# A change to a kernel

A Trainium2 kernel in Tile. Each change is traced through the code before it is run; then its result is given, and at the end why.

## The inputs

From the reference program:

~~~python
D_MODEL = 1024
BATCH = 1
SEQ = 256
DEPTH = 2
N_MIXERS = 3
D_FF = 2816
N_SUB = 3
EPS = 1e-6
A_HEADS = 8
A_DK = D_MODEL // A_HEADS
A_DV = D_MODEL // A_HEADS
A_CHUNK = 64
B_HEADS = 8
B_DH = D_MODEL // (2 * B_HEADS)
B_ROT = B_DH // 4
ROPE_THETA = 500000.0
Q_BLOCK = 128
C_WIDTH = 3
N_A = (DEPTH + 2) // N_MIXERS
N_B = (DEPTH + 1) // N_MIXERS
N_C = DEPTH // N_MIXERS
kernel_name = "hybrid_hgrn2_diffattn_shortconv_macaron"
_drawn_inputs = setup_inputs
def setup_inputs(seed: int = 0) -> dict:
    key = jax.random.key(seed)
    ks = jax.random.split(key, 24)
    D, F = D_MODEL, D_FF
    sD, sF = D ** -0.5, F ** -0.5
    n = jax.random.normal
    return {
        "x": n(ks[0], (BATCH, SEQ, D), jnp.float32),
        "c": n(ks[1], (BATCH, D), jnp.float32),
        "positions": (jnp.arange(SEQ, dtype=jnp.int32)[None, :]
                      + jax.random.randint(ks[2], (BATCH, 1), 0, 4096, dtype=jnp.int32)),
        "ada_w": n(ks[3], (DEPTH, D, 3 * N_SUB * D), jnp.float32) * (0.2 * sD),
        "ada_b": n(ks[4], (DEPTH, 3 * N_SUB * D), jnp.float32) * 0.02,
        "norm_g": 1.0 + 0.02 * n(ks[5], (DEPTH, N_SUB, D), jnp.float32),
        "ffn_wi": n(ks[6], (DEPTH, 2, D, 2 * F), jnp.float32) * sD,
        "ffn_wo": n(ks[7], (DEPTH, 2, F, D), jnp.float32) * sF,
        "a_w_in": n(ks[8], (N_A, D, 4 * D), jnp.float32) * sD,
        "a_w_out": n(ks[9], (N_A, D, D), jnp.float32) * sD,
        "a_lb": 0.5 * n(ks[10], (N_A, D), jnp.float32),
        "a_onorm": 1.0 + 0.02 * n(ks[11], (N_A, A_DV), jnp.float32),
        "b_w_in": n(ks[12], (N_B, D, 3 * D), jnp.float32) * sD,
        "b_w_out": n(ks[13], (N_B, D, D), jnp.float32) * sD,
        "b_qk_g": 1.0 + 0.02 * n(ks[14], (N_B, 2, B_DH), jnp.float32),
        "b_lam": 0.1 * n(ks[15], (N_B, 4, B_DH), jnp.float32),
        "b_subln": 1.0 + 0.02 * n(ks[16], (N_B, 2 * B_DH), jnp.float32),
        "c_w_in": n(ks[17], (N_C, D, 3 * D), jnp.float32) * sD,
        "c_conv": n(ks[18], (N_C, C_WIDTH, D), jnp.float32) * (C_WIDTH ** -0.5),
        "c_w_out": n(ks[19], (N_C, D, D), jnp.float32) * sD,
    }
def setup_inputs(seed=0):
    import zlib
    import numpy as np
    out = dict(_drawn_inputs(seed))
    spreads = {}
    factors = {'a_onorm': 4.413, 'b_qk_g': 5.2, 'b_subln': 6.059}
    for name, (base, spread) in spreads.items():
        noise = np.random.default_rng([zlib.crc32(name.encode()), seed]).standard_normal(out[name].shape)
        drawn = base * np.exp(spread * noise) if base else spread * noise
        out[name] = __import__('jax').numpy.asarray(drawn.astype(out[name].dtype))
    for name, factor in factors.items():
        out[name] = (out[name] * factor).astype(out[name].dtype)
    return out
~~~

## The kernel

This version passes the check below. Parts that the changes do not touch are left out, as marked.

~~~python
import math
from contextlib import ExitStack
import numpy as np
import concourse.bass as bass
import concourse.tile as tile
from concourse import mybir
from concourse._compat import with_exitstack
F32 = mybir.dt.float32
F32R = mybir.dt.float32r
I32 = mybir.dt.int32
U32 = mybir.dt.uint32
AF = mybir.ActivationFunctionType
ALU = mybir.AluOpType
AX = mybir.AxisListType
P = 128
S = 256
D = 1024
KD = D // P
F = 2816
KF = F // P
H = 8
NSUB = 6
EPS = 1e-6
# ... lines 24 to 30 stand in the diff
WO_K = ((0, 8), (8, 8), (16, 6))
DH = 64
# ... lines 33 to 45 stand in the diff
def _constants():
    kc = np.zeros((P, NALL), np.float32)
    idx = np.arange(P)
    kc[:, C_ID:C_ID + P] = np.eye(P)
    def seg(m):
        a = np.zeros((P, P), np.float32)
        for t in range(P):
            b0 = t // (2 * m) * (2 * m)
            mid = b0 + m
            if t >= mid:
                a[mid:t + 1, t] = 1
            else:
                a[t + 1:mid, t] = 1
        return a
    a4 = seg(2)
    a4[:, idx % 4 < 2] *= -1
    mats = [a4] + [seg(m) for m in LEVELS]
    mats.append((idx[:, None] > idx[None, :]).astype(np.float32))
# ... lines 64 to 83 stand in the diff
    for i, m in enumerate(((s // 4 == t // 4) & (s <= t), lev(4), lev(8), lev(16) | lev(32) | lev(64))):
        kc[:, C_KM + i * P:C_KM + (i + 1) * P] = m
    return kc
V_NG = 0
V_AB = V_NG + NSUB * KD
V_LB = V_AB + NSUB * 3 * KD
V_ON = V_LB + KD
# ... lines 91 to 97 stand in the diff
    nc = tc.nc
    const = ctx.enter_context(tc.tile_pool(name="const", bufs=1))
    raws = ctx.enter_context(tc.tile_pool(name="raws", bufs=3))
    whl = ctx.enter_context(tc.tile_pool(name="whl", bufs=3))
    tmp = ctx.enter_context(tc.tile_pool(name="tmp", bufs=3))
    small = ctx.enter_context(tc.tile_pool(name="small", bufs=4))
    ps = ctx.enter_context(tc.tile_pool(name="ps", bufs=4, space=bass.MemoryType.PSUM))
    def mm_tile():
        return ps.tile([P, 512], F32, name="mm", tag="mm", bufs=5)
    def aux_tile():
        return ps.tile([P, 512], F32, name="aux", tag="aux", bufs=3)
    V, A, PE = nc.vector, nc.scalar, nc.tensor
    cact = const.tile([P, D], F32, name="cact")
    crow = raws.tile([1, D], F32, name="crow", tag="raw")
    nc.sync.dma_start(out=crow, in_=c_in.rearrange("(o k) -> o k", o=1))
    vec = const.tile([P, NVEC], F32, name="vec")
    nc.sync.dma_start(out=vec, in_=vecs)
    xT = const.tile([P, KD, S], F32, name="xT")
    kc = const.tile([P, NCONST], F32, name="kc")
    ones = const.tile([P, P], F32, name="ones")
    V.memset(ones, 1.0)
    for i in range(0, D, 512):
        cb = aux_tile()
        PE.matmul(cb, ones[0:1, :], crow[:, i:i + 512], start=True, stop=True)
        A.activation(out=cact[:, i:i + 512], in_=cb, func=AF.Silu)
    eps_t = const.tile([P, 1], F32, name="eps_t")
    V.memset(eps_t, EPS)
    one_t = const.tile([P, 1], F32, name="one_t")
    V.memset(one_t, 1.0)
    halfpi = const.tile([P, 1], F32, name="halfpi")
    V.memset(halfpi, math.pi / 2)
    ident = kc[:, C_ID:C_ID + P]
    mseg = const.tile([P, 8 * P], F32R, name="mseg")
    def load_mseg():
        mraw = raws.tile([P, 8 * P], F32, name="mraw", tag="raw")
        nc.sync.dma_start(out=mraw, in_=kc_in[:, C_M:])
        A.activation(out=mseg, in_=mraw, func=AF.Copy)
    xh = const.tile([P, KD, S + 2], F32R, name="xh")
    xl = const.tile([P, KD, S + 2], F32R, name="xl")
    V.memset(xh[:, :, S:S + 2].bitcast(F32), 0.0)
    V.memset(xl[:, :, S:S + 2].bitcast(F32), 0.0)
    hx = const.tile([P, KD, 2, S], F32R, name="hx")
    hh, hl = hx[:, :, 0], hx[:, :, 1]
    rstd = const.tile([P, S], F32, name="rstd")
    ss = const.tile([P, S], F32, name="ss")
    mod_a = {}
    sums = {}
    class Ada:
# ... lines 146 to 152 left out
        def dots(self):
            if (self.s, self.w) not in sums:
                sums[self.s, self.w] = small.tile([P, KD], F32, name="sums", tag=f"sums{self.w}", bufs=2)
            for d in range(self.n):
                V.tensor_tensor_reduce(out=self.raw[:, d], in0=self.raw[:, d], in1=cact, scale=1.0, scalar=0.0, op0=ALU.mult,
                                       op1=ALU.add, accum_out=sums[self.s, self.w][:, self.d0 + d:self.d0 + d + 1])
        def prep(self):
            self.dots()
            if self.d0 + self.n == KD:
                finish(self.s, self.w, slice(0, KD))
    def finish(s, w, ds):
        def vecs_of(name):
            if (name, s) not in mod_a:
                mod_a[name, s] = small.tile([P, KD], F32, name=name, tag=name, bufs=2)
# ... lines 167 to 169 left out
        bias = vec[:, V_AB + (s * 3 + w) * KD:V_AB + (s * 3 + w + 1) * KD]
        V.tensor_tensor(out=m[:, ds], in0=sm[:, ds], in1=bias[:, ds], op=ALU.add)
        if w == 1:
            a = vecs_of("mod_a")
            V.scalar_tensor_tensor(out=a[:, ds], in0=m[:, ds], scalar=1.0,
                                   in1=vec[:, V_NG + s * KD:V_NG + (s + 1) * KD][:, ds], op0=ALU.add, op1=ALU.mult)
        elif w == 2:
            g = vecs_of("mod_g")
            V.tensor_scalar(out=g[:, ds], in0=m[:, ds], scalar1=1.0, scalar2=1.0 if s % 3 == 1 else 0.5,
                            op0=ALU.add, op1=ALU.mult)
# ... lines 180 to 183 left out
    class W:
        def __init__(self, src, K, N):
            self.src, self.K, self.N = src, K, N
        def dma(self, pool=None):
            self.raw = (pool or raws).tile([P, self.K, self.N], F32, name="raw", tag="raw")
            nc.sync.dma_start(out=self.raw, in_=self.src)
        def prep(self):
            self.hi = whl.tile([P, self.K, self.N], F32R, name="whi", tag="whi")
            self.lo = whl.tile([P, self.K, self.N], F32R, name="wlo", tag="wlo")
# ... lines 193 to 206 left out
    def get(key):
        ensure(pos_of[key])
        return items[pos_of[key]]
    def plan():
        gate = [Ada(0, 2, k, 2) for k in range(0, KD, 2)]
        for s in range(NSUB):
# ... lines 213 to 251 left out
            for i, (key, w) in enumerate(ws):
                pos_of[key] = len(items)
                items.append(w)
                while put < na and put * lim < (i - skip) * na:
                    items.append(ahead[put])
# ... lines 257 to 259 left out
    def scaled_chunk(s, d, squares=True):
        a = mod_a["mod_a", s][:, d:d + 1]
        A.activation(out=xh[:, d, :S], in_=xT[:, d], func=AF.Copy, scale=a)
        V.scalar_tensor_tensor(out=xl[:, d, :S], in0=xT[:, d], scalar=a, in1=xh[:, d, :S].bitcast(F32),
                               op0=ALU.mult, op1=ALU.subtract)
        if squares:
            square_chunk(d)
    def square_chunk(d):
        if d == 0:
            A.activation(out=ss, in_=xT[:, d], func=AF.Square)
        else:
            sq = tmp.tile([P, S], F32, name="sq", tag="sq", bufs=2)
            A.activation(out=sq, in_=xT[:, d], func=AF.Square)
            V.tensor_tensor(out=ss, in0=ss, in1=sq, op=ALU.add)
    def shift_cols(s, ds=slice(0, KD)):
        mv = mod_a["mod0", s].rearrange("p (k o) -> p k o", o=1)[:, ds]
        hc, lc = xh[:, ds, S:S + 1], xl[:, ds, S:S + 1]
        V.tensor_copy(out=hc, in_=mv)
        V.tensor_tensor(out=lc, in0=mv, in1=hc.bitcast(F32), op=ALU.subtract)
    def inv_rms(out_t, sum_ps, n, w=S):
        fact(out=out_t, in_=sum_ps, func=AF.Ln, scale=1.0 / n, bias=eps_t)
        fact(out=out_t, in_=out_t, func=AF.Exp, scale=-0.5)
    def finish_norm():
        pm = aux_tile()
        PE.matmul(pm[:, :S], ones, ss, start=True, stop=True)
        inv_rms(rstd, pm[:, :S], D)
    tab, users = [], []
    def table(name):
        with ExitStack() as es:
            for u in users:
                es.enter_context(tc.issue_after(u))
            ins = A.preload_act_table_set(name)
# ... lines 292 to 294 left out
    def fact(**kw):
        with tc.issue_after(tab[0]):
            users.append(A.activation(**kw).ins)
    def mm3(acc, w, k, c0, rh, rl, start, stop):
        wh, wl = w.hi[:, k, c0:c0 + P], w.lo[:, k, c0:c0 + P]
        PE.matmul(acc, wh, rh, start=start, stop=False)
        PE.matmul(acc, wh, rl, start=False, stop=False)
        PE.matmul(acc, wl, rh, start=False, stop=stop)
    def mm2(acc, w, k, c0, x2, start, stop):
        wh, wl = w.hi[:, k, c0:c0 + P], w.lo[:, k, c0:c0 + P]
        both = x2.rearrange("p a s -> p (a s)")
        if not stop:
            PE.matmul(acc, wh, both, start=start, stop=False)
        PE.matmul(acc[:, :S], wl, x2[:, 0], start=False, stop=False)
        if stop:
            PE.matmul(acc, wh, both, start=start, stop=True)
    def joined(acc):
        t = tmp.tile([P, S], F32, name="post", tag="post", bufs=6)
        A.activation(out=t, in_=acc[:, S:], func=AF.Copy)
        V.tensor_tensor(out=t, in0=acc[:, :S], in1=t, op=ALU.add)
        return t
    def in_two(w, c):
        acc = mm_tile()
# ... lines 318 to 320 left out
    def in_tile(w, c0, lo=0, hi=KD, acc=None):
        acc = acc if acc is not None else mm_tile()
        for k in range(lo, hi):
            mm3(acc[:, :S + 2], w, k, c0, xh[:, k, :], xl[:, k, :], k == 0, k == KD - 1)
        return acc
    def in_first(s, keys):
        todo = [(w, c * P) for w in (get(k) for k in keys) for c in range(2)]
        acc = [in_tile(w, c0, 0, KD - 1) for w, c0 in todo[:2]]
# ... lines 329 to 334 left out
        return res
    def scaled(acc):
        c = small.tile([P, 1], F32, name="col", tag="col", bufs=8)
        V.tensor_copy(out=c, in_=acc[:, S:S + 1])
        t = tmp.tile([P, S], F32, name="post", tag="post", bufs=6)
        V.tensor_tensor(out=t, in0=acc[:, :S], in1=rstd, op=ALU.mult)
        return t, c
    def in_second(keys):
        return [scaled(in_tile(w, c * P)) for w in (get(k) for k in keys) for c in range(2)]
    def in_one(w, c, second=False):
        if second:
            return scaled(in_tile(w, c * P))
        acc = mm_tile()
# ... lines 348 to 362 stand in the diff
        return [in_two(w, c) for w in (get(k) for k in keys) for c in range(2)]
    def drive(filler, active):
        def turn():
            for th in list(active):
                if next(th, active) is active:
                    active.remove(th)
        for _ in filler:
            turn()
        while active:
            turn()
    def lag(n, gen):
        def run(*a):
            for _ in range(n):
                yield
            yield from gen(*a)
        return run
    def mixer_out(s, yh, yl, late):
        ws = [get((s, "out", d)) for d in range(2)]
        todo = [(w, c * P) for w in ws for c in range(2)]
        acc = []
        for w, c0 in todo:
            acc.append(mm_tile())
            for k in range(H - 2):
                mm3(acc[-1][:, :S], w, k, c0, yh[k], yl[k], k == 0, False)
                if k == H // 2 - 2:
                    yield
            yield
        while late:
            yield
        shift_cols(s + 1)
        for d in range(KD):
            if d < 4:
                for k in (H - 2, H - 1):
                    mm3(acc[d][:, :S], todo[d][0], k, todo[d][1], yh[k], yl[k], False, k == H - 1)
                residual(s, d, acc[d])
                continue
            w = get((s, "out", d // 2))
            t = mm_tile()
            for k in range(H):
                mm3(t[:, :S], w, k, (d % 2) * P, yh[k], yl[k], k == 0, k == H - 1)
            residual(s, d, t)
    def normed(s):
        for d in range(KD):
            t = tmp.tile([P, S], F32, name="hn", tag="hn", bufs=3)
            V.scalar_tensor_tensor(out=t, in0=xT[:, d], scalar=mod_a["mod_a", s][:, d:d + 1], in1=rstd,
                                   op0=ALU.mult, op1=ALU.mult)
            b = mod_a["mod0", s][:, d:d + 1]
            A.activation(out=hh[:, d], in_=t, func=AF.Identity, bias=b)
            V.scalar_tensor_tensor(out=hl[:, d], in0=t, scalar=b, in1=hh[:, d].bitcast(F32),
                                   op0=ALU.add, op1=ALU.subtract)
    def act(out_, src, func, **kw):
        ap, col = src
        if col is not None:
            kw["bias"] = col
        (fact if func == AF.Silu else A.activation)(out=out_, in_=ap, func=func, **kw)
    def residual(s, d, acc):
        V.scalar_tensor_tensor(out=xT[:, d], in0=acc[:, :S], scalar=mod_a["mod_g", s][:, d:d + 1], in1=xT[:, d],
                               op0=ALU.mult, op1=ALU.add)
# ... lines 421 to 424 left out
    def split(hi, lo, src):
        A.activation(out=hi, in_=src, func=AF.Copy)
        V.tensor_tensor(out=lo, in0=src, in1=hi.bitcast(F32), op=ALU.subtract)
    def out_product(s, ws_of, K, y2):
        for dp in range(4):
            acc = [mm_tile(), mm_tile()]
# ... lines 431 to 441 left out
    def ffn(s, first=None):
        with tc.tile_pool(name=f"ffn{s}", bufs=1, reuse_waits="tile") as fp:
            a2 = []
            for f2 in range(KF // 2):
                keys = [(s, "wi", f2, 0), (s, "wi", f2, 1)]
                if first:
                    t = [scaled(a) for a in first.pop(0)]
                    if not first:
                        normed(s)
                elif f2 > 1:
                    t = in_rest(s, keys)
                elif f2 == 1:
# ... lines 454 to 464 left out
                for c in range(2):
                    f = f2 * 2 + c
                    gs = tmp.tile([P, S], F32, name="gs", tag="gs")
                    act(gs, t[c], AF.Silu)
                    us = tmp.tile([P, S], F32, name="us", tag="us")
                    up, col = t[2 + c]
# ... lines 471 to 474 left out
                    a2.append(fp.tile([P, 2, S], F32R, name=f"a{f}"))
# ... lines 476 to 478 left out
    def hgrn2(s):
        with tc.tile_pool(name="hg", bufs=2, reuse_waits="tile") as hp, \
                tc.tile_pool(name="hgy", bufs=1, reuse_waits="tile") as yp:
# ... lines 482 to 492 left out
            yh = [yp.tile([P, S], F32R, name=f"yh{h}") for h in range(H)]
            yl = [yp.tile([P, S], F32R, name=f"yl{h}") for h in range(H)]
            def t2(name, n=2 * S, bufs=2):
                return hp.tile([P, n], F32, name=name, tag=name, bufs=bufs)
# ... lines 497 to 507 left out
            def fill():
                for p in range(4):
                    pre = in_first(s, [(s, "in", 0, 1), (s, "in", 0, 0)]) if p == 0 else None
# ... lines 511 to 513 left out
                    for st, key in ((1, "f"), (0, "q"), (3, "g")):
                        for c in range(2):
                            src, col = pre.pop(0) if pre else in_one(get((s, "in", p, st)), c, p == 0)
# ... lines 517 to 528 left out
                            yield
                    yield from in_values(get((s, "in", p, 2)), v)
                    table("silu_and_others")
                    fact(out=qg, in_=qg, func=AF.Silu)
                    table("natural_log_exp_and_others")
                    for c in range(2):
                        sl = slice(c * S, (c + 1) * S)
                        active.append(lag(STAG * c, core)(2 * p + c, qg[:, sl], k_[:, sl], lf[:, sl], v[:, :, c],
                                           qg[:, 2 * S + c * S:2 * S + (c + 1) * S]))
                yield from mixer_out(s, yh, yl, active)
            def core(h, q, k_, lf, v, g):
                tp = aux_tile()
                for t in range(2):
                    PE.transpose(tp[:, t * P:(t + 1) * P], lf[:, t * P:(t + 1) * P], ident)
                lh = hp.tile([P, S], F32R, name="lh")
                ll = hp.tile([P, S], F32R, name="ll")
                split(lh, ll, tp[:, :S])
                for _ in range(LAG_S):
                    yield
                E = hp.tile([P, 8, 2, P], F32, name="E")
                for t in range(2):
                    ga = aux_tile()
                    gb = aux_tile()
                    tl = slice(t * P, (t + 1) * P)
                    m6 = 4 * P + 2 * P
                    PE.matmul(ga, lh[:, tl], mseg[:, :4 * P], start=True, stop=False)
                    PE.matmul(ga, ll[:, tl], mseg[:, :4 * P], start=False, stop=True)
                    PE.matmul(gb[:, :2 * P], lh[:, tl], mseg[:, 4 * P:m6], start=True, stop=False)
                    PE.matmul(gb[:, :2 * P], ll[:, tl], mseg[:, 4 * P:m6], start=False, stop=True)
                    mw = mseg[:, m6 + t * P:m6 + (t + 1) * P]
                    PE.matmul(gb[:, 2 * P:3 * P], lh[:, tl], mw, start=False, stop=False, skip_group_check=True)
                    PE.matmul(gb[:, 2 * P:3 * P], ll[:, tl], mw, start=False, stop=True, skip_group_check=True)
                    fact(out=E[:, 1:5, t, :], in_=ga.rearrange("p (a b) -> p a b", b=P), func=AF.Exp)
                    fact(out=E[:, 0, t, :], in_=ga[:, :P], func=AF.Exp, scale=-1.0)
                    fact(out=E[:, 5:8, t, :], in_=gb[:, :3 * P].rearrange("p (a b) -> p a b", b=P), func=AF.Exp)
                    yield
                q2, k2 = q.rearrange("p (a b) -> p a b", b=P), k_.rearrange("p (a b) -> p a b", b=P)
                V.tensor_tensor(out=E[:, 0], in0=E[:, 0], in1=k2, op=ALU.mult)
                V.tensor_tensor(out=E[:, 1], in0=E[:, 1], in1=q2, op=ALU.mult)
                for i, m in enumerate(LEVELS):
# ... lines 569 to 571 left out
                    V.tensor_tensor(out=ev[:, :, 1], in0=ev[:, :, 1], in1=qv[:, :, 1], op=ALU.mult)
                    V.tensor_tensor(out=ev[:, :, 0], in0=ev[:, :, 0], in1=kv[:, :, 0], op=ALU.mult)
                V.tensor_tensor(out=E[:, 7, 0], in0=E[:, 7, 0], in1=k2[:, 0], op=ALU.mult)
                V.tensor_tensor(out=E[:, 7, 1], in0=E[:, 7, 1], in1=q2[:, 1], op=ALU.mult)
                for _ in range(LAG_H):
                    yield
                att = hp.tile([P, 2, P], F32, name="att")
                nc.gpsimd.memset(att, 0.0)
                pa, pb = aux_tile(), aux_tile()
                for li in range(4):
                    pp = pa if li < 2 else pb
                    o0 = (li % 2) * S
                    for t in range(2):
                        kk = E[:, 0, t] if li == 0 else E[:, 1 + li, t]
                        qq = E[:, 1, t] if li == 0 else E[:, 1 + li, t]
                        PE.matmul(pp[:, o0 + t * P:o0 + (t + 1) * P], kk, qq, start=True, stop=True)
                for t in range(2):
                    o0 = S + t * P
                    PE.matmul(pb[0:64, o0 + 64:o0 + 128], E[:, 6, t, 0:64], E[:, 6, t, 64:128], start=True, stop=True)
                    for b in (0, 64):
                        PE.matmul(pb[b:b + 32, o0 + b + 32:o0 + b + 64], E[:, 5, t, b:b + 32],
                                  E[:, 5, t, b + 32:b + 64], start=True, stop=True, tile_position=(0, b))
                for li in range(4):
                    pp = pa if li < 2 else pb
                    mask = kc[:, C_KM + li * P:C_KM + (li + 1) * P].bitcast(U32)
                    V.copy_predicated(att, mask.rearrange("p (o b) -> p o b", o=1).broadcast_to([P, 2, P]), pp[:, (li % 2) * S:(li % 2 + 1) * S].rearrange("p (a b) -> p a b", b=P))
                po = aux_tile()
                px = po[:, S:S + P]
                PE.matmul(px, E[:, 7, 0], E[:, 7, 1], start=True, stop=True)
                ax = hp.tile([P, P], F32, name="ax")
                A.activation(out=ax, in_=px, func=AF.Copy)
                for _ in range(LAG_O):
                    yield
                PE.matmul(po[:, :P], v[:, 0], att[:, 0], start=True, stop=True)
                PE.matmul(po[:, P:S], v[:, 0], ax, start=True, stop=False)
                PE.matmul(po[:, P:S], v[:, 1], att[:, 1], start=False, stop=True)
                sq = tmp.tile([P, S], F32, name="sqo", tag="gs")
                A.activation(out=sq, in_=po[:, :S], func=AF.Square)
                for _ in range(LAG_N):
                    yield
                pn = aux_tile()
                PE.matmul(pn[:, :S], ones, sq, start=True, stop=True)
                rs = tmp.tile([P, S], F32, name="rso", tag="us")
                inv_rms(rs, pn[:, :S], P)
                V.scalar_tensor_tensor(out=rs, in0=po[:, :S], scalar=vec[:, V_ON:V_ON + 1], in1=rs,
                                       op0=ALU.mult, op1=ALU.mult)
                V.tensor_tensor(out=rs, in0=rs, in1=g, op=ALU.mult)
                split(yh[h], yl[h], rs)
# ... lines 620 to 635 stand in the diff
        rest = 2 * math.pi
        for i in range(7):
            part = rest
            if i < 6:
                e = math.floor(math.log2(rest))
                q = 2.0 ** (e - 5)
                part = math.floor(rest / q) * q
                rest -= part
            V.scalar_tensor_tensor(out=ang, in0=kk, scalar=-part, in1=ang, op0=ALU.mult, op1=ALU.add)
        pif = float(np.nextafter(np.float32(math.pi), np.float32(0)))
# ... lines 646 to 662 stand in the diff
            lv = lp.rearrange("p (a b) d -> p a b d", b=2)
            V.tensor_tensor(out=pr, in0=lv[:, :, 0], in1=lv[:, :, 1], op=ALU.mult)
            dots = yp.tile([P, 2], F32, name="dots")
            V.tensor_reduce(out=dots, in_=pr, axis=AX.X, op=ALU.add)
            fact(out=dots, in_=dots, func=AF.Exp)
            nlam = yp.tile([P, 1], F32, name="nlam")
            V.scalar_tensor_tensor(out=nlam, in0=dots[:, 1:2], scalar=-LAMBDA_INIT, in1=dots[:, 0:1],
                                   op0=ALU.add, op1=ALU.subtract)
            slg = yp.tile([P, 1], F32, name="slg")
            V.tensor_scalar(out=slg, in0=vec[:, V_SL:V_SL + 1], scalar1=1.0 - LAMBDA_INIT, scalar2=None, op0=ALU.mult)
            yh = [yp.tile([P, S], F32R, name=f"byh{h}") for h in range(H)]
            yl = [yp.tile([P, S], F32R, name=f"byl{h}") for h in range(H)]
            scale = DH ** -0.5
            def fill():
# ... lines 677 to 738 stand in the diff
                for b in range(2):
                    for o, n, i in segs:
                        j = 2 * i + b
                        fact(out=sc[:, b, o:o + n], in_=sc[:, b, o:o + n], func=AF.Exp, scale=scale,
                                     bias=mx[:, j:j + 1], accum_out=sm[:, j:j + 1])
                V.reciprocal(sm, sm)
                sv = sm.rearrange("p (i b) -> p i b", b=2)
                V.tensor_scalar(out=sv[:, :, 1], in0=sv[:, :, 1], scalar1=nlam, scalar2=None, op0=ALU.mult)
                for o, n, i in segs:
                    A.activation(out=sc[:, 1, o:o + n], in_=sc[:, 1, o:o + n], func=AF.Copy, scale=sm[:, 2 * i + 1:2 * i + 2])
                    V.scalar_tensor_tensor(out=sc[:, 0, o:o + n], in0=sc[:, 0, o:o + n], scalar=sm[:, 2 * i:2 * i + 1],
# ... lines 750 to 755 stand in the diff
                aT = hp.tile([P, 3, P], F32, name="aT")
# ... lines 757 to 774 stand in the diff
        table("natural_log_exp_and_others")
        with tc.tile_pool(name="st", bufs=4, reuse_waits="tile") as st:
            xs = st.tile([P, KD, S + 2], F32, name="xs", bufs=1)
            V.memset(xs[:, :, S:S + 2], 0.0)
            n0 = len(START)
            units = [it for it in items[:n0] if isinstance(it, W)]
            xv = xT_in.rearrange("(k p) t -> p k t", p=P)
            todo = [(w, c * P) for w in units for c in range(2)]
            pm = aux_tile()
            acc = [mm_tile() if i < 5 else aux_tile() for i in range(8)]
            def load(to):
                while done_dma[0] <= to:
                    it = items[done_dma[0]]
                    it.dma(st) if it in units else it.dma()
# ... lines 789 to 792 left out
            def squares():
                for k in range(KD):
                    sq = tmp.tile([P, S], F32, name="sq", tag="sq", bufs=2)
                    A.activation(out=sq, in_=xT[:, k], func=AF.Square)
                    PE.matmul(pm[:, :S], ones, sq, start=k == 0, stop=k == KD - 1)
                inv_rms(rstd, pm[:, :S], D)
            seen, kdone = [], [0]
            def products(w, k):
                for (u, c0), t in zip(todo, acc):
                    if u is w:
                        PE.matmul(t[:, :S + 2], w.raw[:, k, c0:c0 + P], xs[:, k], start=k == 0, stop=k == KD - 1)
            for i, it in enumerate(items[:n0]):
                load(i + LD)
                if it in units:
                    for k in range(kdone[0]):
                        products(it, k)
                    seen.append(it)
                    continue
                it.dots()
                ds = slice(it.d0, it.d0 + it.n)
                finish(0, it.w, ds)
                if it.w == 1:
                    for k in range(it.d0, it.d0 + it.n):
                        A.activation(out=xs[:, k, :S], in_=xT[:, k], func=AF.Copy, scale=mod_a["mod_a", 0][:, k:k + 1])
                else:
                    V.tensor_copy(out=xs[:, ds, S:S + 1], in_=mod_a["mod0", 0].rearrange("p (k o) -> p k o", o=1)[:, ds])
                    for k in range(it.d0, it.d0 + it.n):
                        for w in seen:
                            products(w, k)
                    kdone[0] = it.d0 + it.n
                    if it.d0 == 0:
                        squares()
# ... lines 825 to 831 stand in the diff
            ffn(s, first if s == 0 else None)
        elif s == 1:
            hgrn2(s)
        else:
            diff_attention(s)
        if s == 0:
            load_mseg()
def kernel(**inputs):
    import concourse.bacc as _bacc
    import concourse.tile as _tile
    from concourse.bass_utils import run_bass_kernel_spmd as _run
# ... lines 843 to 858 stand in the diff
    def units(w):
        w = w.reshape(*w.shape[:-2], w.shape[-2] // P, P, w.shape[-1] // 256, 256)
        return np.ascontiguousarray(np.moveaxis(w, -2, -4).swapaxes(-2, -3))
    ada = g["ada_w"].transpose(0, 2, 1).reshape(2, -1, 2, P, D)
    arrays["ada_w"] = np.ascontiguousarray(ada.swapaxes(2, 3))
    for n in ("ffn_wi", "ffn_wo", "a_w_in", "a_w_out", "b_w_in", "b_w_out"):
        arrays[n] = units(g[n])
    arrays = {f"in_{n}_dram": a for n, a in arrays.items()}
    nc = _bacc.Bacc("TRN2", target_bir_lowering=False, num_devices=1)
    args = [nc.dram_tensor(n, a.shape, mybir.dt.from_np(a.dtype), kind="ExternalInput").ap() for n, a in arrays.items()]
    args.append(nc.dram_tensor("out_0_dram", (D, S), F32, kind="ExternalOutput").ap())
    with _tile.TileContext(nc) as tc:
        trunk(tc, *args)
    r = _run(nc, [arrays], core_ids=[0])
    got = np.asarray(r.results[0]["out_0_dram"])
    return np.ascontiguousarray(got.T).reshape(1, S, D)
~~~

## The check

Each version is built for the chip and then run in the instruction-level simulator with its race detector on. The run must end, and the outputs must be finite and agree with the reference within bounds. A version can fail by a data race, a semaphore race, a deadlock, NaN or inf, wrong values, a read of memory that it has not written, or a refusal by the build. The simulator fills memory that was never written with NaN and refuses most reads of bytes that still belong to an earlier tile. Tile gives a tile its slot at its first write; tiles of one tag take their slots in the order in which the code first writes them, while other ready work may be reordered; a deadlock over slots is found when the kernel is built.

## Change 1, to the kernel above

~~~diff
--- before.py
+++ after.py
@@ -24,7 +24,7 @@
 LF_MIN = -40.0
 NEG = -1.0e30
 START = ((1, 0, 2), (0, 0, 2), None, None, (1, 2, 2), (0, 2, 2), None, (1, 4, 2), (0, 4, 2), None, (1, 6, 2), (0, 6, 1), (0, 7, 1))
-LAG_H, LAG_A, LAG_Q, STAG = 0, 3, 1, 1
+LAG_H, LAG_A, LAG_Q, STAG = 0, 3, 2, 1
 LAG_S, LAG_O, LAG_N, STAGA = 1, 1, 1, 1
 LAMBDA_INIT = 0.8 - 0.6 * math.exp(-0.3 * 1)
 ROT = 16
@@ -33,13 +33,9 @@
 B_ORDER = ((0, 1), (0, 0), (1, 1), (0, 2), (1, 0), (1, 2), (2, 1), (2, 0), (2, 2), (3, 1), (3, 0), (3, 2))
 LEVELS = (4, 8, 16, 32, 64)
 C_ID = 0
-C_BONE = C_ID + P
-C_PERM = C_BONE + P
-C_MASK = C_PERM + P
+C_MASK = C_ID + P
 C_INVF = C_MASK + 3 * P
-C_SIGN = C_INVF + 1
-C_HALF = C_SIGN + 1
-C_KM = C_HALF + 2
+C_KM = C_INVF + ROT // 2
 C_M = C_KM + 4 * P
 NCONST = C_M
 NALL = C_M + 8 * P
@@ -64,20 +60,10 @@
     mats.append((idx[:, None] <= idx[None, :]).astype(np.float32))
     for i, a in enumerate(mats):
         kc[:, C_M + i * P:C_M + (i + 1) * P] = a
-    kc[:, C_BONE:C_BONE + P] = idx[:, None] // DH == idx[None, :] // DH
-    inv = (np.float32(500000.0) ** (-np.arange(0, ROT, 2, dtype=np.float32) / np.float32(ROT))).astype(np.float32)
-    for p in range(P):
-        r = p % DH
-        if r < ROT:
-            partner = p + ROT // 2 if r < ROT // 2 else p - ROT // 2
-            kc[partner, C_PERM + p] = 1
-            kc[p, C_INVF] = inv[r % (ROT // 2)]
-            kc[p, C_SIGN] = -1 if r < ROT // 2 else 1
+    kc[:, C_INVF:C_INVF + ROT // 2] = np.float32(500000.0) ** (-np.arange(0, ROT, 2, dtype=np.float32) / np.float32(ROT))
     tri = np.where(idx[:, None] >= idx[None, :], 0, NEG).astype(np.float32)
     kc[:, C_MASK:C_MASK + P] = tri
     kc[:, C_MASK + 2 * P:C_MASK + 3 * P] = tri
-    kc[:DH, C_HALF] = 1
-    kc[DH:, C_HALF + 1] = 1
     s, t = idx[:, None], idx[None, :]
     def lev(m):
         return (s // (2 * m) == t // (2 * m)) & (s % (2 * m) < m) & (t % (2 * m) >= m)
@@ -91,7 +77,9 @@
 V_QG = V_ON + 1
 V_KG = V_QG + 1
 V_SL = V_KG + 1
-NVEC = V_SL + 1
+V_RQ = V_SL + 1
+V_RK = V_RQ + ROT
+NVEC = V_RK + ROT
 @with_exitstack
 def trunk(ctx: ExitStack, tc, xT_in, c_in, vecs, positions, lam_in, kc_in, ada_w, ffn_wi, ffn_wo,
           a_w_in, a_w_out, b_w_in, b_w_out, out):
@@ -348,15 +336,17 @@
         for k in range(KD):
             mm3(acc[:, :S], w, k, c * P, hh[:, k], hl[:, k], k == 0, k == KD - 1)
         return acc[:, :S], None
+    def rows_tile(w, t, acc):
+        tl = slice(t * P, (t + 1) * P)
+        for k in range(KD):
+            xh_, xl_, wh, wl = hh[:, k, tl], hl[:, k, tl], w.hi[:, k], w.lo[:, k]
+            PE.matmul(acc, xh_, wh, start=k == 0, stop=False)
+            PE.matmul(acc, xl_, wh, start=False, stop=False)
+            PE.matmul(acc, xh_, wl, start=False, stop=k == KD - 1)
     def in_values(w, v):
         for t in range(2):
-            tl = slice(t * P, (t + 1) * P)
             acc = mm_tile()
-            for k in range(KD):
-                xh_, xl_, wh, wl = hh[:, k, tl], hl[:, k, tl], w.hi[:, k], w.lo[:, k]
-                PE.matmul(acc[:, :2 * P], xh_, wh, start=k == 0, stop=False)
-                PE.matmul(acc[:, :2 * P], xl_, wh, start=False, stop=False)
-                PE.matmul(acc[:, :2 * P], xh_, wl, start=False, stop=k == KD - 1)
+            rows_tile(w, t, acc[:, :2 * P])
             A.activation(out=v[:, t], in_=acc[:, :2 * P].rearrange("p (c b) -> p c b", b=P), func=AF.Copy)
             yield
     def in_rest(s, keys):
@@ -620,16 +610,17 @@
             active = []
             drive(fill(), active)
     def rope_tables():
-        n = [0]
-        def t(dt=F32):
-            n[0] += 1
-            return tmp.tile([P, S], dt, name="rt", tag="us" if n[0] % 2 else "gs")
-        pi = t(I32)
-        nc.sync.dma_start(out=pi, in_=positions.partition_broadcast(P))
-        ang = tmp.tile([P, S], F32, name="ang", tag="hn", bufs=3)
-        kk = tmp.tile([P, S], F32, name="kk", tag="hn", bufs=3)
-        V.tensor_copy(out=ang, in_=pi)
-        V.tensor_scalar(out=ang, in0=ang, scalar1=kc[:, C_INVF:C_INVF + 1], scalar2=None, op0=ALU.mult)
+        def t(name, shape, dt=F32):
+            return small.tile([P] + shape, dt, name=name, tag=name, bufs=1)
+        def spread(ap, shape):
+            return ap.broadcast_to([P] + shape)
+        half = ROT // 2
+        pi, pf = t("pi", [2], I32), t("pf", [2])
+        nc.sync.dma_start(out=pi, in_=positions)
+        ang, kk = t("ang", [2, half]), t("kk", [2, half])
+        V.tensor_copy(out=pf, in_=pi)
+        V.tensor_tensor(out=ang, in0=spread(pf.rearrange("p (a o) -> p a o", o=1), [2, half]),
+                        in1=spread(kc[:, C_INVF:C_INVF + half].rearrange("p (o f) -> p o f", o=1), [2, half]), op=ALU.mult)
         magic = float(np.float32(1.5 * 2 ** 23))
         V.tensor_scalar(out=kk, in0=ang, scalar1=1.0 / (2 * math.pi), scalar2=magic, op0=ALU.mult, op1=ALU.add)
         V.tensor_scalar(out=kk, in0=kk, scalar1=-magic, scalar2=None, op0=ALU.add)
@@ -646,17 +637,21 @@
         V.tensor_scalar(out=ang, in0=ang, scalar1=pif, scalar2=-pif, op0=ALU.min, op1=ALU.max)
         yield
         table("trig_and_small")
-        sn = const.tile([P, S], F32, name="sn")
-        cs = const.tile([P, S], F32, name="cs")
-        fact(out=sn, in_=ang, func=AF.Sin)
-        V.tensor_scalar(out=sn, in0=sn, scalar1=kc[:, C_SIGN:C_SIGN + 1], scalar2=None, op0=ALU.mult)
+        sn, cs = t("sn", [2, 2, half]), t("cs", [2, half])
+        fact(out=sn[:, :, 0], in_=ang, func=AF.Sin)
+        V.tensor_scalar(out=sn[:, :, 1], in0=sn[:, :, 0], scalar1=-1.0, scalar2=None, op0=ALU.mult)
         fact(out=cs, in_=ang, func=AF.Abs)
         fact(out=cs, in_=cs, func=AF.Sin, scale=-1.0, bias=halfpi)
-        rope[:] = cs, sn
+        for key, v0 in (("q", V_RQ), ("k", V_RK)):
+            gain = spread(vec[:, v0:v0 + ROT].rearrange("p (o u f) -> p o u f", o=1, f=half), [2, 2, half])
+            tc_, ts = const.tile([P, 2, 2, half], F32, name="rc" + key), const.tile([P, 2, 2, half], F32, name="rs" + key)
+            V.tensor_tensor(out=tc_, in0=spread(cs.rearrange("p a (o f) -> p a o f", o=1), [2, 2, half]), in1=gain, op=ALU.mult)
+            V.tensor_tensor(out=ts, in0=sn, in1=gain, op=ALU.mult)
+            rope[key] = [spread(x.rearrange("p a u f -> p a (u f)").rearrange("p a (o r) -> p a o r", o=1), [2, 4, ROT])
+                         for x in (tc_, ts)]
     def diff_attention(s):
         with tc.tile_pool(name="at", bufs=2, reuse_waits="tile") as hp, \
                 tc.tile_pool(name="aty", bufs=1, reuse_waits="tile") as yp:
-            cs, sn = rope
             lp = yp.tile([P, 4, DH], F32, name="lp")
             nc.sync.dma_start(out=lp, in_=lam_in.partition_broadcast(P))
             pr = yp.tile([P, 2, DH], F32, name="pr")
@@ -677,62 +672,92 @@
                 pre = in_first(s, [(s, "in", 0, 1), (s, "in", 0, 0)])
                 rs = [{} for _ in range(4)]
                 for n, (p, st) in enumerate(B_ORDER):
-                    r = rs[p]
+                    r, w = rs[p], get((s, "in", p, st))
                     if st == 2:
-                        r["v"] = hp.tile([P, 2, 2, P], F32, name="bv")
-                        yield from in_values(get((s, "in", p, 2)), r["v"])
+                        v = hp.tile([P, 2, 2, P], F32, name="bv")
+                        yield from in_values(w, v)
+                        r["v"] = v
+                        continue
+                    src = []
+                    if n < 2:
+                        src, pre = pre[:2], pre[2:]
+                        yield
+                    elif n == 2:
+                        for c in range(2):
+                            src.append(in_one(w, c, True))
+                            yield
+                    else:
+                        acc = mm_tile()
+                        for t in range(2):
+                            rows_tile(w, t, acc[:, t * S:(t + 1) * S])
+                            yield
+                        src = acc
+                    active.append(prep_qk(src, r, "k" if st else "q"))
+                    if not st:
                         for c in range(2):
                             active.append(lag(STAGA * c, core)(2 * p + c, r, c))
-                        continue
-                    for c in range(2):
-                        src = pre.pop(0) if pre else in_one(get((s, "in", p, st)), c, n == 2)
-                        active.append(prep_qk(src, r, "k" if st else "q", c))
-                        yield
                 yield from mixer_out(s, yh, yl, active)
-            def prep_qk(src, r, key, c):
-                t = hp.tile([P, S], F32, name="t" + key, tag="t" + key, bufs=2)
+            def prep_qk(src, r, key):
+                if isinstance(src, list):
+                    acc = aux_tile()
+                    rows = []
+                    for c, (ap, col) in enumerate(src):
+                        x = tmp.tile([P, S], F32, name="xq", tag="us")
+                        A.activation(out=x, in_=ap, func=AF.Identity, bias=col)
+                        rows.append(x)
+                    yield
+                    for c, x in enumerate(rows):
+                        for t in range(2):
+                            PE.transpose(acc[:, t * S + c * P:t * S + (c + 1) * P], x[:, t * P:(t + 1) * P], ident)
+                else:
+                    acc = src
+                sq = hp.tile([P, 2 * S], F32, name="bsq")
+                A.activation(out=sq, in_=acc, func=AF.Square)
+                ss8 = hp.tile([P, 8], F32, name="ss8")
+                V.tensor_reduce(out=ss8, in_=sq.rearrange("p (a d) -> p a d", d=DH), axis=AX.X, op=ALU.add)
+                inv_rms(ss8, ss8, DH)
+                n = hp.tile([P, 8, DH], F32, name="bn")
+                V.tensor_tensor(out=n, in0=acc.rearrange("p (a d) -> p a d", d=DH),
+                                in1=ss8.rearrange("p (a o) -> p a o", o=1).broadcast_to([P, 8, DH]), op=ALU.mult)
+                tc_, ts = rope[key]
+                half = ROT // 2
+                xr = n.rearrange("p (t g) d -> p t g d", g=4)[:, :, :, :ROT]
+                ca = hp.tile([P, 2, 4, ROT], F32, name="ca")
+                sa = hp.tile([P, 2, 4, ROT], F32, name="sa")
+                V.tensor_tensor(out=ca, in0=xr, in1=tc_, op=ALU.mult)
+                V.tensor_tensor(out=sa, in0=xr, in1=ts, op=ALU.mult)
+                for u in range(2):
+                    V.tensor_tensor(out=xr[:, :, :, u * half:(u + 1) * half], in0=ca[:, :, :, u * half:(u + 1) * half],
+                                    in1=sa[:, :, :, (1 - u) * half:(2 - u) * half], op=ALU.add)
+                for _ in range(LAG_Q):
+                    yield
+                tp = aux_tile()
+                nv = n.rearrange("p (t c b) d -> p t c (b d)", c=2, b=2)
+                for c in range(2):
+                    for t in range(2):
+                        PE.transpose(tp[:, c * S + t * P:c * S + (t + 1) * P], nv[:, t, c], ident)
+                o = hp.tile([P, 2, S], F32, name="b" + key)
                 gcol = vec[:, (V_QG if key == "q" else V_KG):(V_QG if key == "q" else V_KG) + 1]
-                sq = tmp.tile([P, S], F32, name="bsq", tag="gs")
-                act(sq, src, AF.Square)
-                ap, col = src
-                if col is None:
-                    A.activation(out=t, in_=ap, func=AF.Copy, scale=gcol)
-                else:
-                    V.tensor_scalar(out=t, in0=ap, scalar1=col, scalar2=gcol, op0=ALU.add, op1=ALU.mult)
-                for _ in range(LAG_Q):
-                    yield
-                pp = aux_tile()
-                PE.matmul(pp[:, S:], kc[:, C_BONE:C_BONE + P], sq, start=True, stop=True)
-                PE.matmul(pp[:, :S], kc[:, C_PERM:C_PERM + P], t, start=True, stop=True)
-                rs = tmp.tile([P, S], F32, name="brs", tag="us")
-                inv_rms(rs, pp[:, S:], DH)
-                u = hp.tile([P, S], F32, name="u" + key)
-                V.tensor_tensor(out=u, in0=pp[:, :S], in1=sn, op=ALU.mult)
-                V.tensor_tensor(out=t, in0=t, in1=cs, op=ALU.mult)
-                V.tensor_tensor(out=u, in0=u, in1=t, op=ALU.add)
-                if key == "q":
-                    o = hp.tile([P, S], F32, name="bq", bufs=4)
-                    V.tensor_tensor(out=o, in0=u, in1=rs, op=ALU.mult)
-                    r["q", c] = o
-                else:
-                    V.tensor_tensor(out=u, in0=u, in1=rs, op=ALU.mult)
-                    for b in range(2):
-                        z = hp.tile([P, S], F32, name=f"kz{b}", bufs=4)
-                        A.activation(out=z, in_=u, func=AF.Copy, scale=kc[:, C_HALF + b:C_HALF + b + 1])
-                        r["k", c, b] = z
+                A.activation(out=o.rearrange("p c t -> p (c t)"), in_=tp, func=AF.Copy, scale=gcol)
+                r[key] = o
             def core(h, r, c):
-                q, v = r["q", c], r["v"][:, :, c]
+                while "q" not in r:
+                    yield
+                yield
+                q, k = r["q"][:, c], r["k"][:, c]
                 segs = ((0, P, 0), (P, 2 * P, 1))
                 sc = hp.tile([P, 2, 3 * P], F32, name="sc")
                 mx = small.tile([P, 4], F32, name="mx", tag="mx")
                 sm = small.tile([P, 4], F32, name="sm", tag="sm")
+                pt = [aux_tile(), aux_tile()]
+                hs = [slice(b * DH, (b + 1) * DH) for b in range(2)]
                 for b in range(2):
-                    pt = aux_tile()
-                    kz = r["k", c, b]
-                    PE.matmul(pt[:, :P], q[:, :P], kz[:, :P], start=True, stop=True)
-                    PE.matmul(pt[:, P:3 * P], q[:, P:], kz, start=True, stop=True)
+                    PE.matmul(pt[b][:, :P], q[hs[b], :P], k[hs[b], :P], start=True, stop=True)
+                for b in range(2):
+                    PE.matmul(pt[b][:, P:3 * P], q[hs[b], P:], k[hs[b], :], start=True, stop=True)
+                for b in range(2):
                     for o, n, i in segs:
-                        V.tensor_tensor_reduce(out=sc[:, b, o:o + n], in0=pt[:, o:o + n],
+                        V.tensor_tensor_reduce(out=sc[:, b, o:o + n], in0=pt[b][:, o:o + n],
                                                in1=kc[:, C_MASK + o:C_MASK + o + n], scale=1.0, scalar=-3.0e38,
                                                op0=ALU.add, op1=ALU.max, accum_out=mx[:, 2 * i + b:2 * i + b + 1])
                 V.tensor_scalar(out=mx, in0=mx, scalar1=-scale, scalar2=None, op0=ALU.mult)
@@ -750,6 +775,9 @@
                                            in1=sc[:, 1, o:o + n], op0=ALU.mult, op1=ALU.add)
                 for _ in range(LAG_A):
                     yield
+                while "v" not in r:
+                    yield
+                v = r["v"][:, :, c]
                 tp = aux_tile()
                 for i in range(3):
                     PE.transpose(tp[:, i * P:(i + 1) * P], sc[:, 0, i * P:(i + 1) * P], ident)
@@ -757,18 +785,25 @@
                 A.activation(out=aT.rearrange("p a b -> p (a b)"), in_=tp[:, :3 * P], func=AF.Copy)
                 yield
                 po = aux_tile()
-                PE.matmul(po[:, :P], v[:, 0], aT[:, 0], start=True, stop=True)
-                PE.matmul(po[:, P:S], v[:, 0], aT[:, 1], start=True, stop=False)
-                PE.matmul(po[:, P:S], v[:, 1], aT[:, 2], start=False, stop=True)
+                PE.matmul(po[:, :P], aT[:, 0], v[:, 0], start=True, stop=True)
+                PE.matmul(po[:, P:S], aT[:, 1], v[:, 0], start=True, stop=False)
+                PE.matmul(po[:, P:S], aT[:, 2], v[:, 1], start=False, stop=True)
                 sq = tmp.tile([P, S], F32, name="asq", tag="gs")
                 A.activation(out=sq, in_=po[:, :S], func=AF.Square)
+                so = hp.tile([P, 2], F32, name="so")
+                V.tensor_reduce(out=so, in_=sq.rearrange("p (a d) -> p a d", d=P), axis=AX.X, op=ALU.add)
+                inv_rms(so, so, P)
+                on = tmp.tile([P, S], F32, name="on", tag="us")
+                for t in range(2):
+                    A.activation(out=on[:, t * P:(t + 1) * P], in_=po[:, t * P:(t + 1) * P], func=AF.Copy, scale=so[:, t:t + 1])
+                yield
                 yield
                 pn = aux_tile()
-                PE.matmul(pn[:, :S], ones, sq, start=True, stop=True)
-                rs = tmp.tile([P, S], F32, name="ars", tag="us")
-                inv_rms(rs, pn[:, :S], P)
-                V.scalar_tensor_tensor(out=rs, in0=po[:, :S], scalar=slg, in1=rs, op0=ALU.mult, op1=ALU.mult)
-                split(yh[h], yl[h], rs)
+                for t in range(2):
+                    PE.transpose(pn[:, t * P:(t + 1) * P], on[:, t * P:(t + 1) * P], ident)
+                A.activation(out=yh[h], in_=pn[:, :S], func=AF.Copy, scale=slg)
+                V.scalar_tensor_tensor(out=yl[h], in0=pn[:, :S], scalar=slg, in1=yh[h].bitcast(F32),
+                                       op0=ALU.mult, op1=ALU.subtract)
             active = []
             drive(fill(), active)
     def start():
@@ -825,7 +860,7 @@
             done_prep[0] = n0
             nc.sync.dma_start(out=kc, in_=kc_in[:, :NCONST])
         return [acc[:4], acc[4:]]
-    rope = []
+    rope = {}
     first = start()
     for s in range(NSUB):
         if s % 3 != 1:
@@ -843,16 +878,18 @@
     g = {k: np.asarray(v) for k, v in inputs.items()}
     def cols(a):
         return np.ascontiguousarray(a.reshape(-1, P).T)
+    def still(a):
+        return cols(np.concatenate([np.ones(ROT, np.float32), a[ROT:]] * 2))
     kc = _constants()
     vecs = np.concatenate([
         cols(g["norm_g"]), cols(g["ada_b"]), cols(g["a_lb"]), cols(g["a_onorm"]),
-        cols(np.concatenate([g["b_qk_g"][0, 0]] * 2)), cols(np.concatenate([g["b_qk_g"][0, 1]] * 2)),
-        cols(g["b_subln"])], axis=1)
+        still(g["b_qk_g"][0, 0]), still(g["b_qk_g"][0, 1]), cols(g["b_subln"]),
+        np.tile(g["b_qk_g"][0, 0, :ROT], (P, 1)), np.tile(g["b_qk_g"][0, 1, :ROT], (P, 1))], axis=1)
     arrays = {
         "xT": np.ascontiguousarray(g["x"][0].T),
         "c": np.ascontiguousarray(g["c"][0]),
         "vecs": np.ascontiguousarray(vecs),
-        "positions": np.ascontiguousarray(g["positions"][0]),
+        "positions": cols(g["positions"][0]),
         "lam": np.ascontiguousarray(g["b_lam"][0]),
         "kc": kc,
     }
~~~

### Trace

1. Hunks in order.
 - Constants: `LAG_Q` goes from 1 to 2. `C_BONE`, `C_PERM`, `C_SIGN` and `C_HALF` go. `C_INVF` becomes 8 columns. `V_RQ` and `V_RK` add 16 `vec` columns each.
 - `rows_tile` is split out of `in_values`, with the output slice as an argument.
 - `rope_tables`: [P,2,8] tiles from `small`, four const tables, and a dict `rope`.
 - `fill`: q and k are built in row layout. For n>=3 one mm tile holds both token blocks. `prep_qk` takes both heads, and the cores are appended with q instead of after v.
 - `prep_qk`: transposes, square, reduce, normalise, rotate, then transposes back into `bq`/`bk`.
 - `core`: waits on `"q"` and `"v"`, runs 64-row products into two aux tiles, makes a row-layout output, yields twice, then transposes and writes `yh`/`yl`.
 - Host: `still`, tiled gains, and `positions` as [128,2].

2. Rope shapes. `cols(positions)` on 256 values gives [128,2], where column a holds token a*128+p, which matches `pi` [P,2]. `ang` is [P,2,8]. `sn[:, :, 0]` is +sin and `sn[:, :, 1]` is -sin. For u=0 the sum takes `sa[..., half:]` = x2·(-sin)·g2, so out1 = x1·cos·g1 - x2·sin·g2. For u=1 it adds x1·sin·g1. That is the rotation with the gain folded in, and `still` puts ones on the first 16 rows so the gain is not applied twice. The values agree.

3. Is the in-place update of `xr` safe? `ca` and `sa` are both complete before `xr` is overwritten, and each is a separate tile. This closes on `V.tensor_tensor(out=sa, in0=xr, ...)` preceding the u loop.

4. PSUM groups. `rows_tile(w, t, acc[:, t*S:(t+1)*S])` gives t=0 a finished group before t=1 starts. The PSUM page says start clears bits and not data, so the first half keeps its sums. In `core`, b=0 uses row tile 0 into `pt[0]` and b=1 uses row tile 64 into `pt[1]`. These are two live aux tiles and so two banks, hence no row-tile conflict within a bank. `pt[b][:, P:3 * P]` reuses the same row tile as its neighbour in that bank. Each Vector op has only one PSUM input.

5. Turns of `drive` for the attention layer. Every fill yield is one turn. n0 gives T1; n1 gives T2; n2 (list, two `in_one`) gives T3-T4; n3 (v0) T5-T6; n4 (q1) T7-T8; n5 (v1) T9-T10; n6 (k2) T11-T12; n7 (q2) T13-T14; n8 (v2) T15-T16; n9 (k3) T17-T18; n10 (q3) T19-T20; n11 (v3) T21-T22. `mixer_out` starts straight after T22.

6. First trip. K0 is appended after T1: x copies at T2, normalise at T3, two `LAG_Q` yields at T3 and T4, and `r["k"]` at T5. Q0 runs one turn later, so `r["q"]` is set at T6. C0 leaves its while loop at T6, takes the extra `yield`, and issues scores at T7. C1 lost its stagger inside the wait and also scores at T7. Is k present then? k0 was set at T5, so yes.

7. Slots. `bn` (2) is held T3-T5, T4-T6 and T6-T8: K1 takes K0's slot, already released. `bk`: k2 is written at T15, and k0 was read at T7. `bv`: v2 is written from T15 and v0 was last read at T11. `sc`: pairs at T7-T10, T12-T15 and T18-T21 fit two slots. The `us` tag (3) holds two `xq` tiles over a yield, with K0's transposed at T3 before Q0's second tile is needed; later `on` needs only two. The aux tiles of each step end inside that step. No slot cycle appears.

8. Middle trip, pair 1. Q1 is appended after T8; it normalises at T9, yields at T9 and T10, and sets q at T11. C2 and C3 score at T12, do `tp` at T15 and `po` at T16, and write `yh[2]`, `yh[3]` at T18. K1 was finished at T8.

9. Pair 2, whose outputs the mixer needs early. Q2 is appended after T14 and its source is an mm tile, so there is no list step. T15: square, normalise, rotate, first lag yield. T16: second lag yield. T17: transposes, then `r[key] = o`. C4 stands behind Q2 in `active`: at T17 it sees "q" and runs the bare `yield`. T18: scores, first `LAG_A` yield. T19 and T20: the other two. T21: `tp`, `aT`, yield. T22: `po`, `so`, `on`, first of the two yields. T23: the second yield. T24: `pn`, then the writes to `yh[4]`, `yl[4]`. C5 spends T15 in its lag and T16 in the wait, passes at T17 and writes `yh[5]`, `yl[5]` also at T24.

10. When does the mixer read those tiles? After T22, `for k in range(H - 2)` on acc[0] issues k=0, 1, 2. At `if k == H // 2 - 2` (k equals 2) it yields, which is T23. On resuming it issues k=3, 4, 5 with `yh[k], yl[k]`, and only after them comes the yield for T24. So `mm3(..., yh[4], yl[4], ...)` and the k=5 products are traced before any instruction has written `byh4`, `byl4`, `byh5` or `byl5`. For the four partial accumulators `while late: yield` guards only k=6 and 7, for it comes after their products for k=0 to 5.

11. Was this margin present before? Old fill used two turns per entry, 24 in all. C4 and C5 were appended after v2 at T18; C4 scored at T19, C5 at T20, each writing four turns later, so C5 wrote at T24, before the mixer began. The removed order let the mixer read finished tiles. Now the write lands at T24 while the read follows T23, one turn short. With one lag yield fewer, it would have landed at T23. The count therefore depends on exactly the raised `LAG_Q`.

12. Can the dependency tracker repair this? It builds read-after-write edges from the access history in traced order; a write traced later is only a write after that read. `byh4` comes from `yp` with its own name and bufs=1, so no earlier write exists under that tile. The read therefore has no producer, and what it finds is memory never written, or bytes of an earlier pool's tile.

13. Pair 3: Q3 finishes at T23, C6 scores at T24, and k=6, 7 wait for `active` to empty. That part is ordered.

14. Weighing: the rotation, the banks and the slots hold. The mixer's products for k=4 and 5 precede their producers on every schedule, since the fault is in trace order. The forecast is a read of unwritten `yh[4]`, reported either by the builder's tile tracking or by the simulator. NaN further on or a build complaint are the less likely labels.

Verdict before the run: it reads memory that it has not written, or goes out of bounds (chance of passing: 5 in 100).

### Result

The version read memory that it had not written, or went out of bounds.

~~~text
RuntimeError: Attempt to read data for sbuf tensor byh4_8012 (id: 1063) accessed memory that's potentially conflicting with
  - a18_7312 (line 465, id: 973)
~~~

## Trying a fix

Step 10 found it: `byh4` is head 4's `yh`, read by the mixer while its bytes still belong to `a18`, the tile the message puts at line 465. The repair must supply one turn before the mixer starts; placed in attention's `fill`, it keeps `LAG_Q` and leaves `hgrn2` alone.

~~~diff
--- before.py
+++ after.py
@@ -697,4 +697,5 @@
                         for c in range(2):
                             active.append(lag(STAGA * c, core)(2 * p + c, r, c))
+                yield
                 yield from mixer_out(s, yh, yl, active)
             def prep_qk(src, r, key):
~~~

The added `yield` is T23. The mixer then issues k=0 to 2 and yields for T24, in which heads 4 and 5 write `yh` and `yl`; k=3 to 5 follow those writes. The products of heads 6 and 7 still stand behind `while late`. The margin is exact, with no spare turn. No tile is added, and pair 3 takes its scores at T24, after pair 2 released `sc`. A value fault hidden until now is the remaining risk. Chance of passing: 89 in 100.

The patched version passed the check.

The run confirms that one more turn in `fill` puts the writes before the reads. It does not show what a chip does, as the patched version was not run on one. The patch cures the fault and keeps `LAG_Q`, but the mixer's first products start a turn later in trace order. "must supply one turn before the mixer starts" is too strong: by the count of turns, one `yield` fewer in `core` before `pn` would also do.

## Why change 1 failed

The deciding rule is Tile's: dependencies come from the access history, so a read traced before its write has no producer. Before the change, the later entry to `mixer_out` protected these products: core 5 wrote in turn 25, the turn of the mixer's first `yield`, and the k=5 products were traced after it.

A chip would be harmed (not run). The Trainium skill's TensorE page, "Matmul & The Clock Gate", says matmuls complete in program order. Tile tracks write-after-read, so the write traced later waits for the products, and they would use stale bytes.

The trace in hindsight. The forecast of the trace was right. Steps 9 and 10 decided it: the write at turn 24 against a read traced after turn 23. The old order's 24 turns in step 11 hold as well. Two claims there are false. The first is that each core wrote four turns after its scores, so that C5 wrote at T24, before the mixer began: three `LAG_A` yields, one after `aT` and one after the square make five turns, so C4 wrote at T24 and C5 at T25, after the mixer's first `yield` but before its k=5 products. The second is "depends on exactly the raised `LAG_Q`". The patched version keeps `LAG_Q` at 2 and gains the turn in `fill`; one `yield` fewer on the path of pair 2 would have the same effect, the bare one after the "q" wait included. The result settles step 12's alternative and step 14's doubt: the bytes were another tile's, and the refusal was of a read. No second fault showed.

To carry over. When a change adds or removes yields in generators driven in turns, the filler included, or moves where they are appended, recount the turn of each last write against the turn in which the consumer's code reads it; a read traced before its write gets no read-after-write dependency in Tile.
